# Router logits computed transposed with a later bias, layer-norm sums folded into the output projection and the pool stage, and the pool stage overlapped with the preceding norm

A Trainium2 kernel in raw Bass, reviewed for correctness before it was run.

## The reference

~~~python
import jax, jax.numpy as jnp
from jax import lax
import numpy as np
D_MODEL = 2048
BATCH = 1
SEQ = 256
DEPTH = 2
DEC_BATCH = 1
DEC_SEQ = 32
PAST_LEN = 256
CHUNK = 64
N_MIXERS = 2
N_LRU_LAYERS = (DEPTH + 1) // 2
N_POOL_LAYERS = DEPTH // 2
D_RNN = D_MODEL
LRU_HEADS = 8
LRU_BLOCK = D_RNN // LRU_HEADS
CONV_WIDTH = 4
LRU_C = 8.0
POOL_WINDOWS = (2, 4, 8, 16)
POOL_GROUPS = 4
POOL_GROUP_DIM = D_MODEL // POOL_GROUPS
POOL_STATE = max(POOL_WINDOWS) - 1
MOE_GROUPS = 4
MOE_EXPERTS_PER_GROUP = 4
N_EXPERTS = MOE_GROUPS * MOE_EXPERTS_PER_GROUP
MOE_TOP_K = 2
D_EXPERT = 512
DEEPNORM_ALPHA = (2.0 * DEPTH) ** 0.25
DEEPNORM_BETA = (8.0 * DEPTH) ** -0.25
LN_EPS = 1e-5
kernel_name = "hawk_pool_hmoe_stream_step"
F32 = jnp.float32
def layer_norm(x, g, b):
    xf = x.astype(F32)
    mu = jnp.mean(xf, axis=-1, keepdims=True)
    var = jnp.mean(jnp.square(xf - mu), axis=-1, keepdims=True)
    y = (xf - mu) * lax.rsqrt(var + LN_EPS) * g.astype(F32) + b.astype(F32)
    return y.astype(x.dtype)
def causal_depthwise_conv(u, prefix, w, b):
    s = u.shape[1]
    ext = jnp.concatenate([prefix.astype(u.dtype), u], axis=1)
    y = b
    for k in range(CONV_WIDTH):
        y = y + ext[:, k:k + s] * w[k]
    return y, ext[:, -(CONV_WIDTH - 1):]
def _lin_combine(left, right):
    a1, b1 = left
    a2, b2 = right
    return a1 * a2, a2 * b1 + b2
def rg_lru_block(x, h0, conv0, w_in, conv_w, conv_b, w_a, b_a, w_x, b_x, lam, w_out):
    bsz, s, _ = x.shape
    proj = jnp.einsum('bsd,de->bse', x, w_in)
    gate_br, u = jnp.split(proj, 2, axis=-1)
    uc, conv_new = causal_depthwise_conv(u, conv0, conv_w, conv_b)
    uh = uc.reshape(bsz, s, LRU_HEADS, LRU_BLOCK)
    r = jax.nn.sigmoid((jnp.einsum('bshi,hij->bshj', uh, w_a) + b_a).astype(F32)).reshape(bsz, s, D_RNN)
    ig = jax.nn.sigmoid((jnp.einsum('bshi,hij->bshj', uh, w_x) + b_x).astype(F32)).reshape(bsz, s, D_RNN)
    log_a = -LRU_C * r * jax.nn.softplus(-lam.astype(F32))
    a = jnp.exp(log_a)
    mult = jnp.sqrt(-jnp.expm1(2.0 * log_a))
    bterm = mult * ig * uc.astype(F32)
    bterm = bterm.at[:, 0].add(a[:, 0] * h0.astype(F32))
    _, h = lax.associative_scan(_lin_combine, (a, bterm), axis=1)
    y = h.astype(x.dtype) * jax.nn.gelu(gate_br)
    out = jnp.einsum('bse,ed->bsd', y, w_out)
    return out, h[:, -1].astype(h0.dtype), conv_new
def pool_mixer(x, prefix, pos0, w_map, scale):
    s = x.shape[1]
    ext = jnp.concatenate([prefix.astype(x.dtype), x], axis=1)
    cs = jnp.pad(jnp.cumsum(ext.astype(F32), axis=1), ((0, 0), (1, 0), (0, 0)))
    pos = pos0 + jnp.arange(s, dtype=F32)
    upper = cs[:, POOL_STATE + 1:]
    outs = []
    for g, w in enumerate(POOL_WINDOWS):
        lo, hi = g * POOL_GROUP_DIM, (g + 1) * POOL_GROUP_DIM
        lower = cs[:, POOL_STATE + 1 - w:POOL_STATE + 1 - w + s, lo:hi]
        count = jnp.minimum(float(w), pos + 1.0)[None, :, None]
        mean = (upper[..., lo:hi] - lower) / count
        diff = (mean - x[..., lo:hi].astype(F32)).astype(x.dtype)
        outs.append(jnp.einsum('bsi,ij->bsj', diff, w_map[g]))
    y = jnp.concatenate(outs, axis=-1) * scale
    return y, ext[:, -POOL_STATE:]
def hier_moe(x, wg, bg, we, be, w_gate_up, w_down):
    bsz, s, d = x.shape
    xt = x.reshape(-1, d)
    t = xt.shape[0]
    lg = (xt @ wg + bg).astype(F32)
    pg = jax.nn.softmax(lg, axis=-1)
    gsel = jnp.argmax(lg, axis=-1)
    p_sel = jnp.max(pg, axis=-1, keepdims=True)
    le = (xt @ we + be).astype(F32).reshape(t, MOE_GROUPS, MOE_EXPERTS_PER_GROUP)
    le_sel = le[jnp.arange(t), gsel]
    topv, topi = lax.top_k(le_sel, MOE_TOP_K)
    wt = jax.nn.softmax(topv, axis=-1) * p_sel
    eidx = gsel[:, None] * MOE_EXPERTS_PER_GROUP + topi
    gates = jnp.sum(jax.nn.one_hot(eidx, N_EXPERTS, dtype=F32) * wt[..., None], axis=1)
    hu = jnp.einsum('td,edf->tef', xt, w_gate_up)
    hg, hv = jnp.split(hu, 2, axis=-1)
    act = jax.nn.silu(hg) * hv * gates[..., None].astype(x.dtype)
    out = jnp.einsum('tef,efd->td', act, w_down)
    return out.reshape(bsz, s, d)
def run_trunk(x, lru_h0, lru_conv0, pool0, pos0,
              lru_w_in, lru_conv_w, lru_conv_b, lru_w_a, lru_b_a, lru_w_x, lru_b_x, lru_lambda, lru_w_out,
              pool_w, pool_scale, ln_g, ln_b,
              moe_router_g_w, moe_router_g_b, moe_router_e_w, moe_router_e_b, moe_w_gate_up, moe_w_down):
    new_h, new_conv, new_pool = [], [], []
    for i in range(DEPTH):
        j = i // N_MIXERS
        if i % N_MIXERS == 0:
            mix, h, c = rg_lru_block(x, lru_h0[j], lru_conv0[j], lru_w_in[j], lru_conv_w[j], lru_conv_b[j],
                                     lru_w_a[j], lru_b_a[j], lru_w_x[j], lru_b_x[j], lru_lambda[j], lru_w_out[j])
            new_h.append(h)
            new_conv.append(c)
        else:
            mix, p = pool_mixer(x, pool0[j], pos0, pool_w[j], pool_scale[j])
            new_pool.append(p)
        x = layer_norm(DEEPNORM_ALPHA * x + mix, ln_g[i, 0], ln_b[i, 0])
        ffn = hier_moe(x, moe_router_g_w[i], moe_router_g_b[i], moe_router_e_w[i], moe_router_e_b[i],
                       moe_w_gate_up[i], moe_w_down[i])
        x = layer_norm(DEEPNORM_ALPHA * x + ffn, ln_g[i, 1], ln_b[i, 1])
    return x, jnp.stack(new_h), jnp.stack(new_conv), jnp.stack(new_pool)
def setup_inputs(seed: int = 0) -> dict:
    key = jax.random.key(seed)
    ks = jax.random.split(key, 24)
    nrm = jax.random.normal
    s_lam = jax.random.uniform(ks[10], (N_LRU_LAYERS, D_RNN), minval=0.9, maxval=0.999)
    return {
        "x_prompt": nrm(ks[0], (BATCH, SEQ, D_MODEL), F32),
        "x_sample": nrm(ks[1], (DEC_BATCH, DEC_SEQ, D_MODEL), F32),
        "state_lru_h": 0.3 * nrm(ks[2], (N_LRU_LAYERS, DEC_BATCH, D_RNN), F32),
        "state_lru_conv": nrm(ks[3], (N_LRU_LAYERS, DEC_BATCH, CONV_WIDTH - 1, D_RNN), F32),
        "state_pool": nrm(ks[4], (N_POOL_LAYERS, DEC_BATCH, POOL_STATE, D_MODEL), F32),
        "lru_w_in": nrm(ks[5], (N_LRU_LAYERS, D_MODEL, 2 * D_RNN), F32) * D_MODEL ** -0.5,
        "lru_conv_w": nrm(ks[6], (N_LRU_LAYERS, CONV_WIDTH, D_RNN), F32) * CONV_WIDTH ** -0.5,
        "lru_conv_b": 0.02 * nrm(ks[7], (N_LRU_LAYERS, D_RNN), F32),
        "lru_w_a": nrm(ks[8], (N_LRU_LAYERS, LRU_HEADS, LRU_BLOCK, LRU_BLOCK), F32) * LRU_BLOCK ** -0.5,
        "lru_b_a": 0.02 * nrm(ks[9], (N_LRU_LAYERS, LRU_HEADS, LRU_BLOCK), F32),
        "lru_w_x": nrm(ks[11], (N_LRU_LAYERS, LRU_HEADS, LRU_BLOCK, LRU_BLOCK), F32) * LRU_BLOCK ** -0.5,
        "lru_b_x": 0.02 * nrm(ks[12], (N_LRU_LAYERS, LRU_HEADS, LRU_BLOCK), F32),
        "lru_lambda": jnp.log(s_lam) - jnp.log1p(-s_lam),
        "lru_w_out": nrm(ks[13], (N_LRU_LAYERS, D_RNN, D_MODEL), F32) * (D_RNN ** -0.5 * DEEPNORM_BETA),
        "pool_w": nrm(ks[14], (N_POOL_LAYERS, POOL_GROUPS, POOL_GROUP_DIM, POOL_GROUP_DIM), F32) * (POOL_GROUP_DIM ** -0.5 * DEEPNORM_BETA),
        "pool_scale": 1.0 + 0.02 * nrm(ks[15], (N_POOL_LAYERS, D_MODEL), F32),
        "ln_g": 1.0 + 0.02 * nrm(ks[16], (DEPTH, 2, D_MODEL), F32),
        "ln_b": 0.02 * nrm(ks[17], (DEPTH, 2, D_MODEL), F32),
        "moe_router_g_w": nrm(ks[18], (DEPTH, D_MODEL, MOE_GROUPS), F32) * D_MODEL ** -0.5,
        "moe_router_g_b": 0.01 * nrm(ks[19], (DEPTH, MOE_GROUPS), F32),
        "moe_router_e_w": nrm(ks[20], (DEPTH, D_MODEL, N_EXPERTS), F32) * D_MODEL ** -0.5,
        "moe_router_e_b": 0.01 * nrm(ks[21], (DEPTH, N_EXPERTS), F32),
        "moe_w_gate_up": nrm(ks[22], (DEPTH, N_EXPERTS, D_MODEL, 2 * D_EXPERT), F32) * D_MODEL ** -0.5,
        "moe_w_down": nrm(ks[23], (DEPTH, N_EXPERTS, D_EXPERT, D_MODEL), F32) * (D_EXPERT ** -0.5 * DEEPNORM_BETA),
    }
def reference(x_prompt, x_sample, state_lru_h, state_lru_conv, state_pool,
              lru_w_in, lru_conv_w, lru_conv_b, lru_w_a, lru_b_a, lru_w_x, lru_b_x, lru_lambda, lru_w_out,
              pool_w, pool_scale, ln_g, ln_b,
              moe_router_g_w, moe_router_g_b, moe_router_e_w, moe_router_e_b, moe_w_gate_up, moe_w_down):
    bp = x_prompt.shape[0]
    dt = x_prompt.dtype
    h0_p = jnp.zeros((N_LRU_LAYERS, bp, D_RNN), dt)
    conv0_p = jnp.zeros((N_LRU_LAYERS, bp, CONV_WIDTH - 1, D_RNN), dt)
    pool0_p = jnp.zeros((N_POOL_LAYERS, bp, POOL_STATE, D_MODEL), dt)
    y_prompt, lru_h_prompt, lru_conv_prompt, pool_prompt = run_trunk(
        x_prompt, h0_p, conv0_p, pool0_p, 0,
        lru_w_in, lru_conv_w, lru_conv_b, lru_w_a, lru_b_a, lru_w_x, lru_b_x, lru_lambda, lru_w_out,
        pool_w, pool_scale, ln_g, ln_b,
        moe_router_g_w, moe_router_g_b, moe_router_e_w, moe_router_e_b, moe_w_gate_up, moe_w_down)
    y_sample, lru_h_sample, lru_conv_sample, pool_sample = run_trunk(
        x_sample, state_lru_h, state_lru_conv, state_pool, PAST_LEN,
        lru_w_in, lru_conv_w, lru_conv_b, lru_w_a, lru_b_a, lru_w_x, lru_b_x, lru_lambda, lru_w_out,
        pool_w, pool_scale, ln_g, ln_b,
        moe_router_g_w, moe_router_g_b, moe_router_e_w, moe_router_e_b, moe_w_gate_up, moe_w_down)
    return (y_prompt, y_sample, lru_h_prompt, lru_conv_prompt, pool_prompt,
            lru_h_sample, lru_conv_sample, pool_sample)
_drawn_inputs = setup_inputs
def setup_inputs(seed=0):
    import zlib
    import numpy as np
    out = dict(_drawn_inputs(seed))
    spreads = {}
    factors = {'lru_b_a': 8.0,
     'lru_b_x': 7.097,
     'pool_scale': 17.885,
     'moe_router_g_b': 8.0,
     'moe_router_e_b': 35.934}
    for name, (base, spread) in spreads.items():
        noise = np.random.default_rng([zlib.crc32(name.encode()), seed]).standard_normal(out[name].shape)
        drawn = base * np.exp(spread * noise) if base else spread * noise
        out[name] = __import__('jax').numpy.asarray(drawn.astype(out[name].dtype))
    for name, factor in factors.items():
        out[name] = (out[name] * factor).astype(out[name].dtype)
    return out
~~~

## The kernel before

This version passed the check below.

Parts that the change does not touch are left out, as marked.

~~~python
import numpy as np
import concourse.bass as bass
from concourse import mybir
from contextlib import ExitStack
F32 = mybir.dt.float32
F32R = mybir.dt.float32r
I32 = mybir.dt.int32
ALU = mybir.AluOpType
ACT = mybir.ActivationFunctionType
AX = mybir.AxisListType
D = 2048
KD = D // 128
TP, TS = 256, 32
T = TP + TS
TILES = [(0, 128), (128, 128), (256, 32)]
HEADS = 8
CW = 4
TG = TP + TS + CW - 1
SEAM = TP + CW - 2
UX = TG + CW - 1
NG, NE = 4, 4
FE = 512
KF = FE // 128
W = 96
MORE = T // (W + 1)
PW = 15
PT = TS + PW
ALPHA = 4.0 ** 0.25
EPS = 1e-5
NSLOT, SLOT = 6, 4096
SLOT0 = 4
C_OUT = 3 * HEADS
N_OUT = 8
C_MOE0 = C_OUT + N_OUT
PER_WIN = 24
C_POOL = C_MOE0 + NG * PER_WIN
C_MOE1 = C_POOL + NG
NPART, PART = 4, 512
PARTS_CHUNK = SLOT // PART
PARTS_WIN = PER_WIN * PARTS_CHUNK
PARTS_OUT = N_OUT * PARTS_CHUNK
WINDOW_ORDER = [("gu", 0), ("gu", 1), ("dn", 0), ("gu", 2), ("dn", 1), ("gu", 3), ("dn", 2), ("dn", 3)]
CHUNKS_OF = {"gu": 4, "dn": 2}
WINDOW_POS = {we: sum(CHUNKS_OF[k] for k, _ in WINDOW_ORDER[:i]) for i, we in enumerate(WINDOW_ORDER)}
WINDOW_PARTS = [(kind, e, q) for kind, e in WINDOW_ORDER for q in range(CHUNKS_OF[kind] * PARTS_CHUNK)]
GU_END = [(WINDOW_POS["gu", e] + CHUNKS_OF["gu"]) * PARTS_CHUNK for e in range(NE)]
SILU_AT = {end + NPART - 1: e for e, end in enumerate(GU_END)}
TRANSPOSE_AT = {end + PARTS_CHUNK: e for e, end in enumerate(GU_END)}
ACT_AT = {end + PARTS_CHUNK + NPART - 1: e for e, end in enumerate(GU_END)}
# ... lines 50 to 60 left out
LRU_LINKS = 28
MOE_LINKS = 5
CREDIT = NSLOT * PARTS_CHUNK
# ... lines 64 to 74 left out
def encoder_step(nc, A, O):
    ctx = ExitStack()
    with ctx:
        def sb(name, shape, dt=F32):
            return ctx.enter_context(nc.sbuf_tensor(name, shape, dt))
        def sem(name):
            return ctx.enter_context(nc.semaphore(name))
        ring = sb("ring", [128, NSLOT, SLOT])
        xT = sb("xT", [128, KD, T])
        z = xT
        with nc.sbuf_tensor("ylo", [128, KD, T], F32R) as ylo:
            pass
        xtok = sb("xtok", [128, 3, D])
        arena = sb("arena", [128, 12 * TG])
        prmT = sb("prmT", [128, 24 * KD])
        wrT = sb("wrT", [128, 2, 20, KD])
        brow = sb("brow", [1, 2, 20])
        ident = sb("ident", [128, 128])
        ones = sb("ones", [128, 128])
        onesd = sb("onesd", [128, 128])
        before = sb("before", [128, 128])
        iota_i = sb("iota_i", [128, 128], I32)
        iota_f = sb("iota_f", [128, 128])
        valid = sb("valid", [128, 3, 1])
        rcount = sb("rcount", [128, 16])
        poolpre = sb("poolpre", [128, PW, KD])
# ... lines 101 to 109 left out
        sqm = sb("sqm", [128, 2 * TG])
        sq = sqm[:, 0:2 * T].rearrange("p (a t) -> p a t", a=2)
        mean = sb("mean", [128, T])
        rstd = sb("rstd", [128, T])
        nmr = sb("nmr", [128, T])
        zsum = sb("zsum", [128, T])
        logit = sb("logit", [128, 3, 20])
        r4 = [sb(f"r4_{i}", [128, 3, 4]) for i in range(4)]
# ... lines 118 to 132 left out
        ps = ctx.enter_context(nc.psum_tensor("ps", [128, 8, 512], F32))
        def carve(tensor, at, *shape):
            n = int(np.prod(shape))
            v = tensor[:, at:at + n]
# ... lines 137 to 147 left out
        P = carve(arena, 2560, 3, W)
        S = carve(arena, 2848, T)
# ... lines 150 to 157 left out
        UC, GG, GS, TR, TX, AA = [carve(arena, i * 2 * TG, 2, TG) for i in range(6)]
        TL = carve(sqm, 0, 2, TG)
        xtf = xtok[:, :, :].rearrange("p i d -> p (i d)")
        yT = carve(xtf, 0, KD, T)
        PX = PW + TP + PW + TS
# ... lines 163 to 183 left out
        vlru = sem("vlru")
        z_ready = [sem(f"z_ready{i}") for i in range(4)]
        zall = [sem(f"zall{i}") for i in range(4)]
        sq_ready = [sem(f"sq_ready{i}") for i in range(4)]
        sq_used = [sem(f"sq_used{i}") for i in range(4)]
        zsum_ready = [sem(f"zsum_ready{i}") for i in range(4)]
        stat_done = [sem(f"stat_done{i}") for i in range(4)]
        var_ready = [sem(f"var_ready{i}") for i in range(4)]
        std_ready = [sem(f"std_ready{i}") for i in range(4)]
        norm_q = [sem(f"norm_q{i}") for i in range(4)]
        x_ready = [sem(f"x_ready{i}") for i in range(4)]
        ax_ready = [sem(f"ax_ready{i}") for i in range(2)]
        two = range(2)
        lg_done = [sem(f"lg_done{i}") for i in two]
        ex_in = [sem(f"ex_in{i}") for i in two]
        ex_out = [sem(f"ex_out{i}") for i in two]
        oh_ready = [sem(f"oh_ready{i}") for i in two]
        cnt_done = [sem(f"cnt_done{i}") for i in two]
        route_ready = [sem(f"route_ready{i}") for i in two]
        P_ready = [sem(f"P_ready{i}") for i in two]
        aux_full = [sem(f"aux_full{i}") for i in two]
        aux_act = [sem(f"aux_act{i}") for i in two]
        aux_dve = [sem(f"aux_dve{i}") for i in two]
        th_ready = [sem(f"th_ready{i}") for i in two]
        gated = [sem(f"gated{i}") for i in two]
        actlo_ready = [sem(f"actlo_ready{i}") for i in two]
        xhi_ready = [sem(f"xhi_ready{i}") for i in two]
        o_act = [sem(f"o_act{i}") for i in two]
        o_dve = [sem(f"o_dve{i}") for i in two]
        vmoe = [sem(f"vmoe{i}") for i in two]
        cst_done, cstT_full, cstT_ready = sem("cst_done"), sem("cstT_full"), sem("cstT_ready")
        pst_full, pst_copied = sem("pst_full"), sem("pst_copied")
        pool_diff = sem("pool_diff")
        out_st, out_y = sem("out_st"), sem("out_y")
# ... lines 218 to 221 left out
        pool_w = A["pool_w"][0].rearrange("g (k p) j -> g p k j", p=128)
        gu_w = [A["moe_w_gate_up"][l].rearrange("e d f -> (e d f)") for l in two]
        dn_w = [A["moe_w_down"][l].rearrange("e f d -> (e f d)") for l in two]
        def ring_at(n):
            return ring[:, slot_of(n), :]
        block = ctx.enter_context(nc.Block())
        @block.sync
        def _(eng):
# ... lines 230 to 268 left out
            def parts_before(l, p):
                return CREDIT + parts_base(l) + p * PARTS_CHUNK
            def window_loads(l, group, seq, base, first=False):
                def snap(v):
                    return v if isinstance(v, int) else eng.snap(v)
# ... lines 274 to 319 left out
        def _(eng):
            eng.memset(ident[:, :], 0.0).then_inc(consts, 1)
            eng.memset(before[:, :], 1.0).then_inc(consts, 1)
            eng.memset(ones[:, :], 1.0).then_inc(consts, 1)
            eng.memset(onesd[:, :], 1.0 / D).then_inc(consts, 1)
            eng.wait_ge(consts, 4)
            eng.affine_select(out=ident[:, :], in_=ident[:, :], compare_op=ALU.not_equal, fill=1.0, base=0,
# ... lines 327 to 330 left out
            for l in two:
                eng.wait_ge(tr_full[1 + l], 12)
                for k in range(KD):
                    eng.tensor_scalar(xT[:, k, :], xT[:, k, :], ALPHA, None, ALU.mult).then_inc(ax_ready[l], 1)
        @block.scalar
        def _(eng):
# ... lines 337 to 357 left out
            def evacuate_x(which, to_feature, part):
                for n in part:
                    if n % 2 and which in (0, 3):
                        continue
                    i, q = n // 4, n % 4
                    t0, m = TILES[i]
                    eng.wait_ge(tr_full[which], n + 1)
                    if to_feature:
                        o = xT[:, 4 * q:4 * q + 4, t0:t0 + m]
                        s = ps[:, 4 + n % 4, :].rearrange("p (k c) -> p k c", k=4)[:, :, 0:m]
                    else:
                        o = xtok[0:m, i, q * 512:(q + 1) * 512]
                        s = ps[0:m, 4 + n % 4, :]
                    eng.activation(o, s, ACT.Copy).then_inc(tr_act[which], 1)
            for l in two:
                eng.dma_start(brow[0:1, l, 0:4], A["moe_router_g_b"][l:l + 1, :]).then_inc(brow_in, 16)
                eng.dma_start(brow[0:1, l, 4:20], A["moe_router_e_b"][l:l + 1, :]).then_inc(brow_in, 16)
            for l in two:
                eng.wait_ge(init_tr, 1 + l)
                eng.activation(wrT[:, l, :, :].rearrange("p j k -> p (j k)"), ps[:, 1 + l, 0:320], ACT.Copy)\
                   .then_inc(init_cp, 1)
            eng.wait_ge(init_tr, 3)
            eng.activation(poolpre[:, :, :].rearrange("p r k -> p (r k)"), ps[:, 3, 0:KD * PW], ACT.Copy)\
               .then_inc(init_cp, 1)
            eng.wait_ge(init_tr, 4)
            eng.activation(prmT[:, 0:336], ps[:, 0, 0:336], ACT.Copy).then_inc(init_cp, 1)
            evacuate_x(0, True, range(12))
            eng.wait_ge(derived, 1)
            eng.activation(sp[1][:, :], sp[0][:, :], ACT.Exp, scale=-1.0).then_inc(lam_exp, 1)
            eng.activation(mark[0:1, 30:31], tiny[0:1, 0:1], ACT.Copy).then_inc(u_copied, 2)
            eng.activation(mark[0:1, 31:32], tiny[0:1, 0:1], ACT.Copy).then_inc(ri_read, 1)
            with eng.Fori(0, HEADS // 2) as it:
                for hh in range(2):
# ... lines 391 to 393 left out
                    for b in range(2):
                        eng.activation(uext[:, b, CW - 1:CW - 1 + TP], ps[:, b, 0:TP], ACT.Copy)
                        eng.activation(uext[:, b, TP + 2 * (CW - 1):UX], ps[:, b, TP:T], ACT.Copy)\
                           .then_inc(u_copied, 1)
                    eng.wait_ge(chunks_done, it * 6 + (3 * hh + 2))
# ... lines 399 to 404 left out
                    for b in range(2):
                        blk = h * 2 + b
                        eng.activation(TR[:, b, :], ps[:, 4 + b, 0:TG], ACT.Tanh, scale=0.5,
                                       bias=half_ba[:, bass.ds(blk, 1)])
                        last = eng.activation(TX[:, b, :], ps[:, 6 + b, 0:TG], ACT.Tanh, scale=0.5,
                                              bias=half_bx[:, bass.ds(blk, 1)])
                    last.then_inc(ri_read, 1)
                    eng.wait_ge(ri_read, it * 2 + (hh + 2))
                    for b in range(2):
                        blk = h * 2 + b
                        c = c_lam[:, bass.ds(blk, 1)]
                        eng.activation(AA[:, b, :], TR[:, b, :], ACT.Exp, scale=c, bias=c)
                        last = eng.activation(TL[:, b, :], TR[:, b, :], ACT.Tanh, scale=c, bias=c)
                    last.then_inc(decay_ready, 1)
                    eng.wait_ge(q_ready, it * 2 + (hh + 1))
                    eng.activation(TL[:, :, :], TL[:, :, :], ACT.Sqrt, scale=-1.0, bias=tiny[:, 0:1])\
                       .then_inc(mult_ready, 1)
            for part in range(PARTS_OUT):
                n, at = C_OUT + part // PARTS_CHUNK, part % PARTS_CHUNK
                if part == NPART:
                    eng.wait_ge(head_done, HEADS + 1)
                    for k in range(KD):
                        eng.activation(yhi[:, k, :], yT[:, k, :], ACT.Copy).then_inc(yhi_ready, 1)
                if at == 0:
                    eng.wait_ge(ring_ready[slot_of(n)], ready_at(n))
                eng.wait_ge(parts_used, part + 1)
                eng.activation(whi[:, part % NPART, :], ring_at(n)[:, at * PART:(at + 1) * PART], ACT.Copy)\
                   .then_inc(hi_ready, 1)
            def layer_norm(n, vec):
                for k in range(KD):
                    if n in (0, 2):
                        eng.wait_ge(z_ready[n], k + 1)
                    elif k == 0:
                        eng.wait_ge(zall[n], 1)
                    if k >= 2:
                        eng.wait_ge(sq_used[n], k - 1)
                    eng.activation(sq[:, k % 2, :], z[:, k, :], ACT.Square).then_inc(sq_ready[n], 1)
                eng.wait_ge(var_ready[n], 1)
                eng.activation(rstd[:, :], rstd[:, :], ACT.Sqrt).then_inc(std_ready[n], 1)
                for k in range(KD):
                    if k % 4 == 0:
                        eng.wait_ge(norm_q[n], k // 4 + 1)
                    g, b = (V_LNG + vec) * KD + k, (V_LNB + vec) * KD + k
                    eng.activation(xT[:, k, :], z[:, k, :], ACT.Identity, scale=prmT[:, g:g + 1],
                                   bias=prmT[:, b:b + 1]).then_inc(x_ready[n], 1)
            def moe(l):
                evacuate_x(1 + l, False, range(0, 4))
                eng.wait_ge(ex_in[l], 1)
                eng.activation(r4[1][:, :, :], r4[0][:, :, :], ACT.Exp).then_inc(ex_out[l], 1)
                eng.wait_ge(ex_in[l], 2)
                eng.activation(r1[3][:, :, :], r1[2][:, :, :], ACT.Exp).then_inc(ex_out[l], 1)
                evacuate_x(1 + l, False, range(4, 12))
                if l == 0:
                    eng.wait_ge(cstT_full, 1)
                    eng.activation(cstT[:, :], ps[:, 2, 0:128], ACT.Copy).then_inc(cstT_ready, 1)
                    eng.wait_ge(cstT_ready, 1)
                    dst = [O["lru_conv_prompt"][0, 0, k] for k in range(3)] + [O["lru_conv_sample"][0, 0, k] for k in range(3)]
# ... lines 462 to 464 left out
                eng.wait_ge(route_ready[l], 1)
                n_win = eng.value_load(route_i[0:1, l, 0:1], min_val=NG, max_val=NG + MORE)
                base = C_MOE0 if l == 0 else C_MOE1
                with eng.Fori(0, n_win) as w:
                    seq = w if l == 0 else w + act_extra[0]
                    parts0 = parts_base(l) + NPART
                    def high_part(i):
# ... lines 472 to 474 left out
                        eng.wait_ge(parts_used, seq * PARTS_WIN + (parts0 - NPART + i + 1))
                        eng.activation(whi[:, i % NPART, :], ring_at(n)[:, at * PART:(at + 1) * PART], ACT.Copy)\
                           .then_inc(hi_ready, 1)
                    for i in range(NPART):
                        high_part(i)
                    eng.wait_ge(aux_full[l], w * 26 + 1)
                    eng.activation(S[0:W, :], ps[0:W, 6, 0:T], ACT.Copy).then_inc(aux_act[l], 1)
                    eng.wait_ge(aux_full[l], w * 26 + 2)
                    eng.activation(gslot[0:W, :], ps[0:W, 7, 0:NE], ACT.Copy, scale=0.5).then_inc(aux_act[l], 1)
                    for q in range(4):
                        eng.wait_ge(aux_full[l], w * 26 + (3 + q))
                        eng.activation(xhi[:, 4 * q:4 * q + 4, :],
                                       ps[:, 6 + q % 2, 0:4 * W].rearrange("p (k w) -> p k w", k=4), ACT.Copy)\
                           .then_inc(xhi_ready[l], 1)
                    for i in range(NPART, PARTS_WIN):
# ... lines 490 to 494 left out
                        if i in ACT_AT:
                            e = ACT_AT[i]
                            eng.wait_ge(aux_full[l], w * 26 + (7 + e))
                            eng.activation(acthi[:, e % 2, :], ps[:, 6 + e % 2, 0:KF * W], ACT.Copy)\
                               .then_inc(aux_act[l], 1)
                        high_part(i)
                    eng.wait_ge(parts_used, seq * PARTS_WIN + (parts0 + PARTS_WIN))
                    for b in range(2):
                        last = eng.activation(osb[0:W, b * 512:(b + 1) * 512], ps[0:W, 2 + b, :], ACT.Copy)
                    last.then_inc(o_act[l], 1)
                if l == 0:
                    act_extra.append(eng.snap(n_win - NG))
            act_extra = []
            layer_norm(0, 0)
            moe(0)
            layer_norm(1, 1)
            for q in range(4):
                eng.wait_ge(pst_full, q + 1)
                eng.activation(prow_out[:, q * 512:(q + 1) * 512], ps[0:PT, 4 + q, :], ACT.Copy)\
                   .then_inc(pst_copied, 1)
            eng.wait_ge(pst_copied, 4)
            eng.dma_start(O["pool_prompt"][0, 0], prow_out[0:PW, :]).then_inc(out_st, 16)
            eng.dma_start(O["pool_sample"][0, 0], prow_out[TS:PT, :]).then_inc(out_st, 16)
            layer_norm(2, 2)
            eng.wait_ge(out_st, 160)
            moe(1)
            layer_norm(3, 3)
            evacuate_x(3, False, range(12))
            eng.wait_ge(out_st, 160)
        @block.tensor
        def _(eng):
            mm = nc.tensor.matmul
            eng.wait_ge(consts, 7)
            def transpose_x(which, to_feature, part=range(12)):
                for n in part:
                    i, q = n // 4, n % 4
                    t0, m = TILES[i]
                    if to_feature and q == 0:
                        eng.wait_ge(x_in[i], 16)
                    if n >= 4 and which in (0, 3):
                        eng.wait_ge((tr_act if n % 2 == 0 else tr_dve)[which], (n - 4) // 2 + 1)
                    elif n >= 4:
                        eng.wait_ge(tr_act[which], n - 3)
                    for b in range(4):
                        k = 4 * q + b
                        if to_feature:
                            last = nc.tensor.transpose(ps[:, 4 + n % 4, b * 128:b * 128 + m],
                                                       xtok[0:m, i, k * 128:(k + 1) * 128], ident[0:m, 0:m])
                        else:
# ... lines 544 to 565 left out
            with eng.Fori(0, HEADS // 2) as it:
                for hh in range(2):
# ... lines 568 to 585 left out
                    for a in range(2):
                        for b in range(2):
                            for k in range(2):
                                last = mm(ps[:, 4 + 2 * a + b, 0:TG], wv[:, a, k, b * 128:(b + 1) * 128], UC[:, k, :],
                                          start=(k == 0), stop=(k == 1))
                    last.then_inc(chunks_done, 1)
            for i in range(N_OUT):
                if i >= 3:
                    eng.wait_ge(z_ready[0], 2 * (i - 2))
                for q in range(PARTS_CHUNK):
                    part = i * PARTS_CHUNK + q
# ... lines 597 to 599 left out
                    for k in (2 * q, 2 * q + 1):
                        for b in range(2):
                            at = (k % 2) * 256 + b * 128
                            hi, lo = (a[:, part % NPART, at:at + 128] for a in (whi, wlo))
                            o = ps[:, (2 * i + b) % 6, 0:T]
                            mm(o, hi, yhi[:, k, :], start=(k == 0), stop=False)
                            mm(o, hi, ylo[:, k, :], start=False, stop=False)
                            last = mm(o, lo, yhi[:, k, :], start=False, stop=(k == KD - 1))
                    last.then_inc(parts_used, 1)
            def layer_norm(n):
                for k in range(KD):
                    eng.wait_ge(sq_ready[n], k + 1)
                    mm(ps[:, 6, 0:T], onesd[:, :], sq[:, k % 2, :], start=(k == 0), stop=(k == KD - 1))\
                        .then_inc(sq_used[n], 1)
                eng.wait_ge(zsum_ready[n], 1)
                mm(ps[:, 7, 0:T], onesd[:, :], zsum[:, :], start=True, stop=True).then_inc(stat_done[n], 1)
            def moe(l):
                if l == 0:
                    eng.wait_ge(brow_in, 64)
                for i, (t0, m) in enumerate(TILES):
                    o = ps[0:m, 0, i * 32:i * 32 + 20]
                    mm(o, ones[0:1, 0:m], brow[0:1, l, :], start=True, stop=False)
                    for k in range(KD):
                        if i == 0:
                            eng.wait_ge(x_ready[2 * l], k + 1)
                        last = mm(o, xT[:, k, t0:t0 + m], wrT[:, l, :, k], start=False, stop=(k == KD - 1))
                last.then_inc(lg_done[l], 1)
                transpose_x(1 + l, False, range(4))
                eng.wait_ge(oh_ready[l], 1)
                for i in range(3):
                    for j in range(i + 1):
                        mm(ps[:, 1, i * 4:i * 4 + 4], (before if j == i else ones)[:, :], Gh[:, j, :],
                           start=(j == 0), stop=(j == i))
                for j in range(3):
                    last = mm(ps[:, 1, 16:20], ones[:, :], Gh[:, j, :], start=(j == 0), stop=(j == 2))
                last.then_inc(cnt_done[l], 1)
                transpose_x(1 + l, False, range(4, 12))
                if l == 0:
                    eng.wait_ge(cst_done, 1)
                    nc.tensor.transpose(ps[:, 2, 0:128], cst[:, :, :].rearrange("p b j -> p (b j)"), ident[:, :])\
                        .then_inc(cstT_full, 1)
                base = C_MOE0 if l == 0 else C_MOE1
                eng.wait_ge(tr_act[1 + l], 12)
                eng.wait_ge(route_ready[l], 1)
                n_win = eng.value_load(route_i[0:1, l, 0:1], min_val=NG, max_val=NG + MORE)
                with eng.Fori(0, n_win) as w:
                    seq = w if l == 0 else w + pe_extra[0]
# ... lines 647 to 676 left out
                    for i, (kind, e, q) in enumerate(WINDOW_PARTS):
# ... lines 678 to 698 left out
                        eng.wait_ge(lo_ready, seq * PARTS_WIN + (parts_base(l) + CREDIT + i + 1))
                        mm(o, hi, whi[:, i % NPART, :], start=start, stop=False)
                        mm(o, lo, whi[:, i % NPART, :], start=False, stop=False)
                        mm(o, hi, wlo[:, i % NPART, :], start=False, stop=stop).then_inc(parts_used, 1)
                    eng.wait_ge(o_act[l], w + 2)
                    eng.wait_ge(o_dve[l], w + 2)
                    for j in range(KD):
                        if j < 2:
                            eng.wait_ge(actlo_ready[l], w * 4 + (3 + j))
                        else:
                            eng.wait_ge(aux_dve[l], w * 20 + (5 + j))
                        mm(ps[:, 6 + j % 2, 0:T], osb[0:W, j * 128:(j + 1) * 128], S[0:W, :], start=True, stop=True)\
                            .then_inc(aux_full[l], 1)
                if l == 0:
                    pe_extra.append(eng.snap(n_win - NG))
            pe_extra = []
            layer_norm(0)
            moe(0)
            layer_norm(1)
            eng.wait_ge(x_ready[1], KD)
            for q in range(4):
                for b in range(4):
                    last = nc.tensor.transpose(ps[0:PT, 4 + q, b * 128:(b + 1) * 128], xT[:, 4 * q + b, T - PT:T],
                                               ident[:, :])
                last.then_inc(pst_full, 1)
            for g in range(NG):
                n = C_POOL + g
                eng.wait_ge(pool_diff, g + 1)
                eng.wait_ge(ring_ready[slot_of(n)], pe_extra[0] * 64 + ready_at(n))
                wv = ring_at(n)[:, 0:2048].rearrange("p (k j) -> p k j", k=4)
                if g >= 1:
                    eng.wait_ge(z_ready[2], 4 * g)
                for b in range(4):
                    for k in range(4):
                        last = mm(ps[:, b, 0:T], wv[:, k, b * 128:(b + 1) * 128], pdiff[g % 2][:, k, :],
                                  start=(k == 0), stop=(k == 3))
                last.then_inc(chunks_done, 1)
            eng.wait_ge(pst_copied, 4)
            layer_norm(2)
            moe(1)
            layer_norm(3)
            eng.wait_ge(x_ready[3], KD)
            transpose_x(3, False)
        @block.vector
        def _(eng):
            V = nc.vector
            link = SelfOrder(eng, vself)
            TS_, TT_, STT = V.tensor_scalar, V.tensor_tensor, V.scalar_tensor_tensor
            def evacuate_x(which, to_feature, part=range(12)):
                for n in part:
                    if n % 2 == 0:
                        continue
                    i, q = n // 4, n % 4
                    t0, m = TILES[i]
                    eng.wait_ge(tr_full[which], n + 1)
                    if to_feature:
                        o = xT[:, 4 * q:4 * q + 4, t0:t0 + m]
                        s = ps[:, 4 + n % 4, :].rearrange("p (k c) -> p k c", k=4)[:, :, 0:m]
                    else:
# ... lines 758 to 846 left out
                    STT(yT[:, bass.ds(h * 2, 2), TP:T], GG[:, :, TP:T], 0.5, TR[:, :, TG - TS:TG], ALU.mult, ALU.mult)\
                        .then_inc(head_done, 1)
                lk.check()
            signal(cst_done, 1)
            def out_add(i):
                eng.wait_ge(parts_used, NPART + (i + 1) * PARTS_CHUNK)
                for b in range(2):
                    k = 2 * i + b
                    STT(z[:, k, :], xT[:, k, :], ALPHA, ps[:, k % 6, 0:T], ALU.mult, ALU.add).then_inc(z_ready[0], 1)
            for part in range(PARTS_OUT):
                n, at = C_OUT + part // PARTS_CHUNK, part % PARTS_CHUNK
                if part == NPART:
                    eng.wait_ge(head_done, HEADS + 1)
                    for k in range(KD):
                        eng.wait_ge(yhi_ready, k + 1)
                        TT_(ylo[:, k, :], yT[:, k, :], yhi[:, k, :].bitcast(F32), ALU.subtract).then_inc(ylo_ready, 1)
                if part >= PARTS_CHUNK + NPART and (part - NPART) % PARTS_CHUNK == 0:
                    out_add((part - NPART) // PARTS_CHUNK - 1)
                eng.wait_ge(hi_ready, part + 1)
                TT_(wlo[:, part % NPART, :], ring_at(n)[:, at * PART:(at + 1) * PART],
                    whi[:, part % NPART, :].bitcast(F32), ALU.subtract).then_inc(lo_ready, 1)
            out_add(N_OUT - 1)
            eng.wait_ge(z_ready[0], KD)
            eng.wait_ge(parts_used, NPART + PARTS_OUT)
            def layer_norm(n):
                V.tensor_reduce(zsum[:, :], z[:, :, :].rearrange("p k t -> p t k"), AX.X, ALU.add)\
                    .then_inc(zsum_ready[n], 1)
                eng.wait_ge(stat_done[n], 1)
                link(V.tensor_copy(mean[:, :], ps[:, 7, 0:T]))
                link(TT_(nmr[:, :], mean[:, :], mean[:, :], ALU.mult))
                link(STT(nmr[:, :], ps[:, 6, 0:T], EPS, nmr[:, :], ALU.add, ALU.subtract))
                TS_(rstd[:, :], nmr[:, :], EPS * 0.5, None, ALU.max).then_inc(var_ready[n], 1)
                eng.wait_ge(std_ready[n], 1)
                link(V.reciprocal(rstd[:, :], rstd[:, :]))
                link(STT(nmr[:, :], mean[:, :], -1.0, rstd[:, :], ALU.mult, ALU.mult))
                for q in range(4):
                    zq = z[:, 4 * q:4 * q + 4, :]
                    link(TT_(zq, zq, rstd[:, :].unsqueeze(1).to_broadcast([128, 4, T]), ALU.mult))
                    TT_(zq, zq, nmr[:, :].unsqueeze(1).to_broadcast([128, 4, T]), ALU.add).then_inc(norm_q[n], 1)
            def bc(v, n):
                return v.to_broadcast([128, 3, n])
            def first_max(out, v, m, tmp, tmp1):
                link(V.tensor_reduce(m[:, :, 0], v[:, :, :], AX.X, ALU.max))
                link(TT_(tmp[:, :, :], v[:, :, :], bc(m[:, :, :], 4), ALU.is_equal))
                fw = firstw[:, :].unsqueeze(1).to_broadcast([128, 3, 4])
                link(TT_(tmp[:, :, :], tmp[:, :, :], fw, ALU.mult))
                link(V.tensor_reduce(tmp1[:, :, 0], tmp[:, :, :], AX.X, ALU.max))
                link(TT_(out[:, :, :], tmp[:, :, :], bc(tmp1[:, :, :], 4), ALU.is_equal))
            def moe(l):
# ... lines 896 to 899 left out
                lg = logit[:, :, 0:4]
                link(V.tensor_reduce(r1[0][:, :, 0], lg, AX.X, ALU.max))
                TT_(r4[0][:, :, :], lg, bc(r1[0][:, :, :], 4), ALU.subtract).then_inc(ex_in[l], 1)
                link(TT_(r4[2][:, :, :], lg, bc(r1[0][:, :, :], 4), ALU.is_equal))
                fw = firstw[:, :].unsqueeze(1).to_broadcast([128, 3, 4])
                link(TT_(r4[2][:, :, :], r4[2][:, :, :], fw, ALU.mult))
                link(V.tensor_reduce(r1[1][:, :, 0], r4[2][:, :, :], AX.X, ALU.max))
                link(TT_(Gh[:, :, :], r4[2][:, :, :], bc(r1[1][:, :, :], 4), ALU.is_equal))
                TT_(Gh[:, :, :], Gh[:, :, :], bc(valid[:, :, :], 4), ALU.mult).then_inc(oh_ready[l], 1)
# ... lines 909 to 965 left out
                def one_hot():
                    for i in range(3):
                        ins = TS_(P[:, i, :], iota_f[:, 0:W], slotno[:, i, :], None, ALU.is_equal)
                    return ins.then_inc(P_ready[l], 1)
                one_hot()
                eng.wait_ge(ax_ready[l], KD)
# ... lines 972 to 1018 left out
                if l == 0:
                    dve_extra.append(eng.snap(n_win - NG))
            def pool_add(g):
                eng.wait_ge(pst_full, g + 1)
                link(TS_(z[:, 4 * g:4 * g + 4, :], xT[:, 4 * g:4 * g + 4, :], ALPHA, None, ALU.mult))
                eng.wait_ge(chunks_done, C_OUT + g + 1)
                for b in range(4):
                    k = 4 * g + b
                    c = V_SCALE * KD + k
                    STT(z[:, k, :], ps[:, b, 0:T], prmT[:, c:c + 1], z[:, k, :], ALU.mult, ALU.add)\
                        .then_inc(z_ready[2], 1)
            dve_extra = []
            layer_norm(0)
            link(V.memset(xtok[:, 2, :], 0.0))
            moe(0)
            layer_norm(1)
            eng.wait_ge(x_ready[1], KD)
            Ls = PW + TP
            for g in range(NG):
                win = 2 << g
                blk = slice(4 * g, 4 * g + 4)
                V.memset(pext[:, :, 0:PW], 0.0)
                V.tensor_copy(pext[:, :, PW:Ls], xT[:, blk, 0:TP])
                V.tensor_copy(pext[:, :, Ls:Ls + PW], poolpre[:, :, blk].rearrange("p r k -> p k r"))
                link(V.tensor_copy(pext[:, :, Ls + PW:PX], xT[:, blk, TP:T]))
                src = pext
                for j in range(g + 1):
                    step = 1 << j
                    lo = 2 * step - 1
# ... lines 1048 to 1050 left out
                if g >= 2:
                    eng.wait_ge(z_ready[2], 4 * (g - 1))
                pd = pdiff[g % 2]
                STT(pd[:, :, 0:TP], src[:, :, PW:Ls], 1.0 / win, xT[:, blk, 0:TP], ALU.mult, ALU.subtract)
                link(STT(pd[:, :, TP:T], src[:, :, Ls + PW:PX], 1.0 / win, xT[:, blk, TP:T], ALU.mult, ALU.subtract))
                rc = rcount[:, 0:win - 1].unsqueeze(1).to_broadcast([128, 4, win - 1])
                link(TT_(src[:, :, PW:PW + win - 1], src[:, :, PW:PW + win - 1], rc, ALU.mult))
                TT_(pd[:, :, 0:win - 1], src[:, :, PW:PW + win - 1], xT[:, blk, 0:win - 1], ALU.subtract)\
                    .then_inc(pool_diff, 1)
                eng.wait_ge(pool_diff, g + 1)
                if g >= 1:
                    pool_add(g - 1)
            pool_add(NG - 1)
            eng.wait_ge(z_ready[2], KD)
            layer_norm(2)
            link(V.memset(xtok[:, 2, :], 0.0))
            moe(1)
            layer_norm(3)
            evacuate_x(3, False)
_INS = ["x_prompt", "x_sample", "state_lru_h", "state_lru_conv", "state_pool", "lru_w_in", "lru_conv_w", "lru_conv_b",
        "lru_w_a", "lru_b_a", "lru_w_x", "lru_b_x", "lru_lambda", "lru_w_out", "pool_w", "pool_scale", "ln_g", "ln_b",
        "moe_router_g_w", "moe_router_g_b", "moe_router_e_w", "moe_router_e_b", "moe_w_gate_up", "moe_w_down"]
_OUTS = [("y_prompt", (1, TP, D)), ("y_sample", (1, TS, D)), ("lru_h_prompt", (1, 1, D)),
         ("lru_conv_prompt", (1, 1, CW - 1, D)), ("pool_prompt", (1, 1, PW, D)), ("lru_h_sample", (1, 1, D)),
         ("lru_conv_sample", (1, 1, CW - 1, D)), ("pool_sample", (1, 1, PW, D))]
def kernel(**inputs):
    import concourse.bacc as bacc
    from concourse.bass_utils import run_bass_kernel_spmd as run
    nc = bacc.Bacc("TRN2", target_bir_lowering=False, num_devices=1)
    arrays = {f"in_{name}": np.ascontiguousarray(inputs[name]) for name in _INS}
    A = {name: nc.dram_tensor(f"in_{name}", arrays[f"in_{name}"].shape, F32, kind="ExternalInput").ap() for name in _INS}
    O = {name: nc.dram_tensor(f"out_{name}", shape, F32, kind="ExternalOutput").ap() for name, shape in _OUTS}
    encoder_step(nc, A, O)
    r = run(nc, [arrays], core_ids=[0])
    return tuple(r.results[0][f"out_{name}"] for name, _ in _OUTS)
~~~

## The change

The router now uses its 20 weight columns as the stationary operand and streams all 288 tokens once per feature block. It adds the bias on the scalar engine and transposes the small result back to token rows. The layer-norm sum before the first MoE is accumulated as each output block is added, and the one after the pool mixer is accumulated by the tensor engine beside the sum of squares. The pool loop starts on each quarter of the features as soon as that quarter is normalised, so transposes, pooling, squares and statistics overlap.

~~~diff
--- before.py
+++ after.py
@@ -87,9 +87,10 @@
         xtok = sb("xtok", [128, 3, D])
         arena = sb("arena", [128, 12 * TG])
         prmT = sb("prmT", [128, 24 * KD])
         wrT = sb("wrT", [128, 2, 20, KD])
-        brow = sb("brow", [1, 2, 20])
+        brow = sb("brow", [20, 2])
+        lgT = sb("lgT", [20, T])
         ident = sb("ident", [128, 128])
         ones = sb("ones", [128, 128])
         onesd = sb("onesd", [128, 128])
         before = sb("before", [128, 128])
@@ -193,8 +194,10 @@
         norm_q = [sem(f"norm_q{i}") for i in range(4)]
         x_ready = [sem(f"x_ready{i}") for i in range(4)]
         ax_ready = [sem(f"ax_ready{i}") for i in range(2)]
         two = range(2)
+        lgT_done = [sem(f"lgT_done{i}") for i in two]
+        lgT_ready = [sem(f"lgT_ready{i}") for i in two]
         lg_done = [sem(f"lg_done{i}") for i in two]
         ex_in = [sem(f"ex_in{i}") for i in two]
         ex_out = [sem(f"ex_out{i}") for i in two]
         oh_ready = [sem(f"oh_ready{i}") for i in two]
@@ -369,10 +372,10 @@
                         o = xtok[0:m, i, q * 512:(q + 1) * 512]
                         s = ps[0:m, 4 + n % 4, :]
                     eng.activation(o, s, ACT.Copy).then_inc(tr_act[which], 1)
             for l in two:
-                eng.dma_start(brow[0:1, l, 0:4], A["moe_router_g_b"][l:l + 1, :]).then_inc(brow_in, 16)
-                eng.dma_start(brow[0:1, l, 4:20], A["moe_router_e_b"][l:l + 1, :]).then_inc(brow_in, 16)
+                eng.dma_start(brow[0:4, l:l + 1], A["moe_router_g_b"][l].rearrange("(j o) -> j o", o=1)).then_inc(brow_in, 16)
+                eng.dma_start(brow[4:20, l:l + 1], A["moe_router_e_b"][l].rearrange("(j o) -> j o", o=1)).then_inc(brow_in, 16)
             for l in two:
                 eng.wait_ge(init_tr, 1 + l)
                 eng.activation(wrT[:, l, :, :].rearrange("p j k -> p (j k)"), ps[:, 1 + l, 0:320], ACT.Copy)\
                    .then_inc(init_cp, 1)
@@ -429,17 +432,19 @@
                     eng.wait_ge(ring_ready[slot_of(n)], ready_at(n))
                 eng.wait_ge(parts_used, part + 1)
                 eng.activation(whi[:, part % NPART, :], ring_at(n)[:, at * PART:(at + 1) * PART], ACT.Copy)\
                    .then_inc(hi_ready, 1)
-            def layer_norm(n, vec):
-                for k in range(KD):
+            def squares(n, blocks):
+                for k in blocks:
                     if n in (0, 2):
                         eng.wait_ge(z_ready[n], k + 1)
                     elif k == 0:
                         eng.wait_ge(zall[n], 1)
                     if k >= 2:
                         eng.wait_ge(sq_used[n], k - 1)
                     eng.activation(sq[:, k % 2, :], z[:, k, :], ACT.Square).then_inc(sq_ready[n], 1)
+            def layer_norm(n, vec):
+                squares(n, range(12 if n == 2 else 0, KD))
                 eng.wait_ge(var_ready[n], 1)
                 eng.activation(rstd[:, :], rstd[:, :], ACT.Sqrt).then_inc(std_ready[n], 1)
                 for k in range(KD):
                     if k % 4 == 0:
@@ -447,8 +452,12 @@
                     g, b = (V_LNG + vec) * KD + k, (V_LNB + vec) * KD + k
                     eng.activation(xT[:, k, :], z[:, k, :], ACT.Identity, scale=prmT[:, g:g + 1],
                                    bias=prmT[:, b:b + 1]).then_inc(x_ready[n], 1)
             def moe(l):
+                if l == 0:
+                    eng.wait_ge(brow_in, 64)
+                eng.wait_ge(lgT_done[l], 1)
+                eng.activation(lgT[:, :], ps[0:20, 1, 0:T], ACT.Identity, bias=brow[:, l:l + 1]).then_inc(lgT_ready[l], 1)
                 evacuate_x(1 + l, False, range(0, 4))
                 eng.wait_ge(ex_in[l], 1)
                 eng.activation(r4[1][:, :, :], r4[0][:, :, :], ACT.Exp).then_inc(ex_out[l], 1)
                 eng.wait_ge(ex_in[l], 2)
@@ -509,10 +518,12 @@
             moe(0)
             layer_norm(1, 1)
             for q in range(4):
                 eng.wait_ge(pst_full, q + 1)
-                eng.activation(prow_out[:, q * 512:(q + 1) * 512], ps[0:PT, 4 + q, :], ACT.Copy)\
+                eng.activation(prow_out[:, q * 512:(q + 1) * 512], ps[0:PT, 4 + q % 2, :], ACT.Copy)\
                    .then_inc(pst_copied, 1)
+                if q >= 1:
+                    squares(2, range(4 * q - 4, 4 * q))
             eng.wait_ge(pst_copied, 4)
             eng.dma_start(O["pool_prompt"][0, 0], prow_out[0:PW, :]).then_inc(out_st, 16)
             eng.dma_start(O["pool_sample"][0, 0], prow_out[TS:PT, :]).then_inc(out_st, 16)
             layer_norm(2, 2)
@@ -605,25 +616,30 @@
                             mm(o, hi, yhi[:, k, :], start=(k == 0), stop=False)
                             mm(o, hi, ylo[:, k, :], start=False, stop=False)
                             last = mm(o, lo, yhi[:, k, :], start=False, stop=(k == KD - 1))
                     last.then_inc(parts_used, 1)
+            def square_sum(n, k):
+                eng.wait_ge(sq_ready[n], k + 1)
+                return mm(ps[:, 6, 0:T], onesd[:, :], sq[:, k % 2, :], start=(k == 0), stop=(k == KD - 1))\
+                    .then_inc(sq_used[n], 1)
             def layer_norm(n):
                 for k in range(KD):
-                    eng.wait_ge(sq_ready[n], k + 1)
-                    mm(ps[:, 6, 0:T], onesd[:, :], sq[:, k % 2, :], start=(k == 0), stop=(k == KD - 1))\
-                        .then_inc(sq_used[n], 1)
+                    square_sum(n, k)
                 eng.wait_ge(zsum_ready[n], 1)
                 mm(ps[:, 7, 0:T], onesd[:, :], zsum[:, :], start=True, stop=True).then_inc(stat_done[n], 1)
+            def pool_stats(g):
+                for k in range(4 * g, 4 * g + 4):
+                    eng.wait_ge(z_ready[2], k + 1)
+                    mm(ps[:, 7, 0:T], onesd[:, :], z[:, k, :], start=(k == 0), stop=(k == KD - 1))
+                    square_sum(2, k)
             def moe(l):
-                if l == 0:
-                    eng.wait_ge(brow_in, 64)
+                for k in range(KD):
+                    eng.wait_ge(x_ready[2 * l], k + 1)
+                    last = mm(ps[0:20, 1, 0:T], wrT[:, l, :, k], xT[:, k, :], start=(k == 0), stop=(k == KD - 1))
+                last.then_inc(lgT_done[l], 1)
+                eng.wait_ge(lgT_ready[l], 1)
                 for i, (t0, m) in enumerate(TILES):
-                    o = ps[0:m, 0, i * 32:i * 32 + 20]
-                    mm(o, ones[0:1, 0:m], brow[0:1, l, :], start=True, stop=False)
-                    for k in range(KD):
-                        if i == 0:
-                            eng.wait_ge(x_ready[2 * l], k + 1)
-                        last = mm(o, xT[:, k, t0:t0 + m], wrT[:, l, :, k], start=False, stop=(k == KD - 1))
+                    last = nc.tensor.transpose(ps[0:m, 0, i * 32:i * 32 + 20], lgT[:, t0:t0 + m], ident[0:20, 0:20])
                 last.then_inc(lg_done[l], 1)
                 transpose_x(1 + l, False, range(4))
                 eng.wait_ge(oh_ready[l], 1)
                 for i in range(3):
@@ -714,16 +730,17 @@
             pe_extra = []
             layer_norm(0)
             moe(0)
             layer_norm(1)
-            eng.wait_ge(x_ready[1], KD)
-            for q in range(4):
+            for g in range(NG):
+                n = C_POOL + g
+                eng.wait_ge(x_ready[1], 4 * g + 4)
+                if g >= 2:
+                    eng.wait_ge(pst_copied, g - 1)
                 for b in range(4):
-                    last = nc.tensor.transpose(ps[0:PT, 4 + q, b * 128:(b + 1) * 128], xT[:, 4 * q + b, T - PT:T],
+                    last = nc.tensor.transpose(ps[0:PT, 4 + g % 2, b * 128:(b + 1) * 128], xT[:, 4 * g + b, T - PT:T],
                                                ident[:, :])
                 last.then_inc(pst_full, 1)
-            for g in range(NG):
-                n = C_POOL + g
                 eng.wait_ge(pool_diff, g + 1)
                 eng.wait_ge(ring_ready[slot_of(n)], pe_extra[0] * 64 + ready_at(n))
                 wv = ring_at(n)[:, 0:2048].rearrange("p (k j) -> p k j", k=4)
                 if g >= 1:
@@ -732,10 +749,12 @@
                     for k in range(4):
                         last = mm(ps[:, b, 0:T], wv[:, k, b * 128:(b + 1) * 128], pdiff[g % 2][:, k, :],
                                   start=(k == 0), stop=(k == 3))
                 last.then_inc(chunks_done, 1)
-            eng.wait_ge(pst_copied, 4)
-            layer_norm(2)
+                if g >= 1:
+                    pool_stats(g - 1)
+            pool_stats(NG - 1)
+            mm(ps[0:1, 0, 0:2], onesd[:, 0:1], onesd[:, 0:2], start=True, stop=True).then_inc(stat_done[2], 1)
             moe(1)
             layer_norm(3)
             eng.wait_ge(x_ready[3], KD)
             transpose_x(3, False)
@@ -852,8 +871,15 @@
                 eng.wait_ge(parts_used, NPART + (i + 1) * PARTS_CHUNK)
                 for b in range(2):
                     k = 2 * i + b
                     STT(z[:, k, :], xT[:, k, :], ALPHA, ps[:, k % 6, 0:T], ALU.mult, ALU.add).then_inc(z_ready[0], 1)
+                    eng.wait_ge(z_ready[0], k + 1)
+                    if k == 0:
+                        link(V.tensor_copy(zsum[:, :], z[:, 0, :]))
+                    elif k < KD - 1:
+                        link(TT_(zsum[:, :], zsum[:, :], z[:, k, :], ALU.add))
+                    else:
+                        TT_(zsum[:, :], zsum[:, :], z[:, k, :], ALU.add).then_inc(zsum_ready[0], 1)
             for part in range(PARTS_OUT):
                 n, at = C_OUT + part // PARTS_CHUNK, part % PARTS_CHUNK
                 if part == NPART:
                     eng.wait_ge(head_done, HEADS + 1)
@@ -867,23 +893,28 @@
                     whi[:, part % NPART, :].bitcast(F32), ALU.subtract).then_inc(lo_ready, 1)
             out_add(N_OUT - 1)
             eng.wait_ge(z_ready[0], KD)
             eng.wait_ge(parts_used, NPART + PARTS_OUT)
-            def layer_norm(n):
-                V.tensor_reduce(zsum[:, :], z[:, :, :].rearrange("p k t -> p t k"), AX.X, ALU.add)\
-                    .then_inc(zsum_ready[n], 1)
+            def ln_stats(n):
+                if n in (1, 3):
+                    V.tensor_reduce(zsum[:, :], z[:, :, :].rearrange("p k t -> p t k"), AX.X, ALU.add)\
+                        .then_inc(zsum_ready[n], 1)
                 eng.wait_ge(stat_done[n], 1)
                 link(V.tensor_copy(mean[:, :], ps[:, 7, 0:T]))
                 link(TT_(nmr[:, :], mean[:, :], mean[:, :], ALU.mult))
                 link(STT(nmr[:, :], ps[:, 6, 0:T], EPS, nmr[:, :], ALU.add, ALU.subtract))
                 TS_(rstd[:, :], nmr[:, :], EPS * 0.5, None, ALU.max).then_inc(var_ready[n], 1)
                 eng.wait_ge(std_ready[n], 1)
                 link(V.reciprocal(rstd[:, :], rstd[:, :]))
                 link(STT(nmr[:, :], mean[:, :], -1.0, rstd[:, :], ALU.mult, ALU.mult))
+            def ln_quarter(n, q):
+                zq = z[:, 4 * q:4 * q + 4, :]
+                link(TT_(zq, zq, rstd[:, :].unsqueeze(1).to_broadcast([128, 4, T]), ALU.mult))
+                TT_(zq, zq, nmr[:, :].unsqueeze(1).to_broadcast([128, 4, T]), ALU.add).then_inc(norm_q[n], 1)
+            def layer_norm(n):
+                ln_stats(n)
                 for q in range(4):
-                    zq = z[:, 4 * q:4 * q + 4, :]
-                    link(TT_(zq, zq, rstd[:, :].unsqueeze(1).to_broadcast([128, 4, T]), ALU.mult))
-                    TT_(zq, zq, nmr[:, :].unsqueeze(1).to_broadcast([128, 4, T]), ALU.add).then_inc(norm_q[n], 1)
+                    ln_quarter(n, q)
             def bc(v, n):
                 return v.to_broadcast([128, 3, n])
             def first_max(out, v, m, tmp, tmp1):
                 link(V.tensor_reduce(m[:, :, 0], v[:, :, :], AX.X, ALU.max))
@@ -1030,12 +1061,16 @@
             dve_extra = []
             layer_norm(0)
             link(V.memset(xtok[:, 2, :], 0.0))
             moe(0)
-            layer_norm(1)
-            eng.wait_ge(x_ready[1], KD)
+            ln_stats(1)
+            ln_quarter(1, 0)
+            ln_quarter(1, 1)
             Ls = PW + TP
             for g in range(NG):
+                if 1 <= g < NG - 1:
+                    ln_quarter(1, g + 1)
+                eng.wait_ge(x_ready[1], 4 * g + 4)
                 win = 2 << g
                 blk = slice(4 * g, 4 * g + 4)
                 V.memset(pext[:, :, 0:PW], 0.0)
                 V.tensor_copy(pext[:, :, PW:Ls], xT[:, blk, 0:TP])
@@ -1060,9 +1095,8 @@
                 eng.wait_ge(pool_diff, g + 1)
                 if g >= 1:
                     pool_add(g - 1)
             pool_add(NG - 1)
-            eng.wait_ge(z_ready[2], KD)
             layer_norm(2)
             link(V.memset(xtok[:, 2, :], 0.0))
             moe(1)
             layer_norm(3)
~~~

## The check

The check is the build for the chip, then a run in the instruction-level simulator with its race detector on. The run must end, and the outputs must be finite and agree with the reference within bounds. The ways it can end:

A. it passes
B. a data race: two accesses to the same memory (SBUF, PSUM or DRAM) that nothing orders, a PSUM bank conflict among them
C. a semaphore race: a wait that different increments can meet, or an increment or clear that is not ordered with a wait and can change what the wait sees
D. deadlock or hang: instructions wait on each other for ever, whether the build finds the cycle, the simulator stops, or the run times out
E. NaN or inf turns up in an output or on the way
F. wrong values: finite, but they differ from the reference by more than the check allows
G. a read of memory that was never written or still holds another tile's data, or an access out of bounds
H. the build refuses the kernel: no space, an operand or instruction that the hardware rules do not allow, or a check of the builder such as low-precision accumulation
I. the chip stops the program with an error

## The review, before the run

**Pool stage, order of waits (most at risk).** The three queues now run as follows, with g counted from 0.
- PE: T0 M0 T1 M1 S0 T2 M2 S1 T3 M3 S2 S3, for transposes, pool matmuls and `pool_stats`.
- DVE: Q0 Q1 D0 Q2 D1 A0 Q3 D2 A1 D3 A2 A3, for `ln_quarter`, pool differences and `pool_add`.
- ACT: all of `layer_norm(1, 1)`, then C0, C1, squares 0-3, C2, squares 4-7, C3, squares 8-11, then 12-15.

ACT cannot copy anything until Q3. Q3 needs only A0, which needs T0 and M0, and neither of those waits for ACT's copies. S0 needs squares 0-3, which need Q3, T0, T1 and A0. All of these precede S0 or are independent of it. T2 waits `pst_copied` 1 and T3 waits 2; C0 and C1 precede them. A1 needs M1, issued before S0. D3 needs `x_ready[1]` 16, which Q3 releases. Squares with k >= 2 wait `sq_used[2]` k-1, met by the preceding `square_sum`. No cycle remains.

**Banks 4 and 5.** They are now reused for quarters 2 and 3 behind `eng.wait_ge(pst_copied, g - 1)`. The old `wait_ge(pst_copied, 4)` before the norm is gone. The next writer is `transpose_x` in `moe(1)`, behind `x_ready[2]`, and ACT raises that only after its own `wait_ge(pst_copied, 4)`. Ordered.

**Banks 6 and 7.** The two accumulation groups lie in separate banks, and nothing else writes there while they are open. The first norm-2 write follows `x_ready[1]` >= 4, hence DVE's linked reads of both banks in `ln_stats(1)`.

**Bank 0.** The small matmul that raises `stat_done[2]` follows `z_ready[2]` 16, so `pool_add(3)` has read the bank. PE completes in order, so the increment covers both sums. That single increment replaces DVE's dropped `z_ready[2]` wait.

**z aliases xT.** `pool_add(g)` overwrites quarter g after `pst_full` g+1 and after its own differences. `ln_quarter(1, g + 1)` touches only the following quarter, which is read again behind `x_ready[1]`. `rstd` and `nmr` are rewritten only after `stat_done[2]`. PE's and ACT's reads of `z` finish before `stat_done[2]`, hence before `ln_quarter(2, 0)`.

**Router.**
- The output `ps[0:20, 1, 0:T]` is 288 fp32 columns, inside one bank.
- Bank 1 was last read by `out_add` or `pool_add`, and both are ordered before `x_ready[2*l]`.
- ACT reads it after `lgT_done`. PE waits `lgT_ready` before the transposes, and the count matmuls into bank 1 come later.
- The transposes take [20, m] with `ident[0:20, 0:20]` to [m, 20], at the old addresses. Rows past 32 of tile 2 hold stale finite data, as before.
- Four bias DMAs of 16 make the 64 that ACT now waits for. Rows 0:4 and 4:20 match the weight order.
- `lgT` is rewritten in `moe(1)` only after `lgT_done[1]`. The in-place ALPHA scaling on GpSimd follows `tr_full`, after the router reads.

**Norm 0.** Each add waits `z_ready[0]` k+1, then chains through `link`. The first add is a copy, so nothing unwritten is read. The last raises `zsum_ready[0]` once. The next writer of `zsum` follows `stat_done[0]`.

An overlay of `yhi` on `zsum` would be a danger, since `zsum` is now written while the projection runs. However, `sqm` and `zsum` are allocated together, and ACT could already write `sq` during the last four parts in the passing version. An overlay covering both would have raced there.

**Numerics.** Bias last and a different sum order move the logits by rounding only. A flipped selection is very unlikely. The mean by `onesd` is the same quantity.

**Build.** `lgT` costs 1152 bytes per partition, and two semaphore pairs are added. The full SBUF budget is partly hidden. The strided stationary `wrT[:, l, :, k]` and the [16, 1] DMA are legal forms.

The place deserving least trust is the interleaved pool loop, because three queues depend on each other there.

A 88%, B 4%, C 1%, D 2%, E 0.5%, F 1.5%, G 1%, H 1.5%, I 0.5%

Forecast: A

## The result

The version passed the check. It also gave the right result on a Trainium2 chip.

## Which parts matter

Each of these was run through the same check:

- the change without its part at lines 609 to 737 (from `def layer_norm(n):`) of the kernel before: was refused by the build ("IndexError: too many indices for AP: access pattern is 2-dimensional, but 3 were indexed /   line 1109, in kernel: encoder_step(nc, A, O) /   line 535, in encoder_step: @block.tensor")

## Why

The version passed the check and gave the right result on a Trainium2 chip. What follows reads the reasons from the code.

**Interleaved pool loop.** On the tensor queue, `pool_stats(g - 1)` stands after the transposes and matmuls of quarter g. On the scalar queue, `squares(2, range(4 * q - 4, 4 * q))` stands after the copy of quarter q.
- The first statistics step therefore needs squares 0 to 3. They stand behind the copy that waits for `pst_full` 2, and the transposes that raise it are already behind the tensor engine.
- The scalar engine reaches its first copy only after all of `layer_norm(1, 1)`, which needs the fourth `ln_quarter`. The vector engine issues that one at g = 2, after `pool_add(0)`, and nothing up to there needs a scalar copy.
- A small slip would be `pool_stats(g)` inside the loop. The tensor engine would wait for `sq_ready[2]` before issuing the transposes of quarter 1. The scalar engine would stand at `pst_full` 2, ahead of its first square. Each would wait for the other (not run).

**Banks 4 and 5.** Four quarters now share two banks. `eng.wait_ge(pst_copied, g - 1)` holds the transposes of quarter 2 until the copy of quarter 0 is done, and those of quarter 3 until the copy of quarter 1. The same order also follows from `pool_stats(g - 2)`, which stands before them on the tensor queue: it waits for squares that stand behind the copy of quarter g - 1 on the scalar queue. The explicit wait states the order at the reuse itself.

**Open sums in banks 6 and 7.** The sum of `z` and the sum of squares alternate, each with one `start=(k == 0)`. The Trainium skill's page "PSUM — Partial Sum Buffer" says a first matmul clears the written bits of its own 2 KiB bank only, so two groups in two banks do not disturb each other.

**The closing signal.** `stat_done[2]` is raised by a small matmul into bank 0 after both sums. The skill's page "TensorE: Matmul & The Clock Gate" says matmuls complete in program order, so this increment covers them. `pool_stats` has also waited for `z_ready[2]` 16. That orders the last read of bank 0, and it replaces the vector engine's dropped wait before it reads `z` again.

**Quarter-wise in-place use of `xT`.** `eng.wait_ge(x_ready[1], 4 * g + 4)` admits exactly the finished quarters. `pool_add(g)` overwrites quarter g only after `pst_full` g + 1 and after the `pool_diff` wait. A wait for `4 * g` would let both engines read a quarter still being normalised (not run).

**Router.** Bank 1 holds the transposed logits and later the counts. `lgT_done` orders the scalar read, and `lgT_ready` orders the transposes and everything after them on the tensor queue. Four bias transfers of 16 meet `wait_ge(brow_in, 64)`, which now stands on the engine that reads `brow`.

**First norm.** Each step on `zsum` follows `eng.wait_ge(z_ready[0], k + 1)`, and all but the last go through `link`. The last one raises `zsum_ready[0]` once.

**The run with a part left out.** With the tensor engine's part from `def layer_norm(n):` on kept old, the build stopped with "IndexError: too many indices for AP: access pattern is 2-dimensional, but 3 were indexed". The old `brow[0:1, l, :]` takes three indices, and `brow` is now `[20, 2]`. This shows that the declaration and the tensor part must change together. It says nothing about the synchronisation, since that build never reached the simulator.

**Not settled.** No run tested any single wait. Several overlays are declared in lines left out, so their safety rests on the pass and not on visible code.

## On a chip

A simulator pass shows no failure on the paths and inputs of that run, and it is no proof for a chip. Here the chip also gave the right result, as the result above states. The closing matmul's signal rests on matmuls completing in program order, which the skill's tensor-engine page reports for hardware.

## The review in hindsight

The forecast was right. The deciding step was laying the three queues side by side and finding that "Q3 needs only A0, which needs T0 and M0, and neither of those waits for ACT's copies". That closed one plausible cycle. Treating the small matmul as covering both sums, and as a replacement for the dropped wait, closed the next risk.

One overlap was not checked. The squares of norm 2 write `sq`, a view of `sqm`, while the pool buffers are live. It is not wholly new: in the version before, squares 0 and 1 waited for `z_ready[2]` 1 and 2 but not for the end of the pool stage, so both halves of `sq` could already be written during it. Sizes also rule out a pool buffer carved from `sqm`. `sqm` holds 2 × 291 = 582 values per partition. A `pdiff` buffer needs 4 × 288 = 1152 and `pext` needs 4 × 318 = 1272, so neither fits inside it.

"Rows past 32 of tile 2 hold stale finite data, as before" was stated without a visible line. The output addresses are indeed unchanged, but the vector engine's read of them is left out.

## What to carry to other kernels

When a stage is interleaved with its neighbour, write each engine's queue as one ordered list, and check that every wait is met by something that does not stand behind that wait. Accumulation groups held open together, each with its own `start` on the same partitions, belong in separate PSUM banks, and one later matmul's increment can stand for all earlier ones because matmuls complete in order. When a tensor's shape changes, change all its users at once: here the tensor engine's part left old was refused by the build.
